# Final RMSNorm tail: mean by a full-width matmul, gains applied early, rstd as a spread row tile

A Trainium2 kernel in Tile, reviewed for correctness before it was run.

## The reference

~~~python
import math
import jax, jax.numpy as jnp
from jax import lax
import numpy as np
D_MODEL = 1024
BATCH = 1
SEQ = 512
DEPTH = 1
HEAD_DIM = 64
N_DIFF_HEADS = (D_MODEL // 2) // (2 * HEAD_DIM)
N_DIL_HEADS = (D_MODEL // 2) // HEAD_DIM
DIFF_WIDTH = N_DIFF_HEADS * 2 * HEAD_DIM
DIL_WIDTH = N_DIL_HEADS * HEAD_DIM
MIX_WIDTH = DIFF_WIDTH + DIL_WIDTH
D_FF = 256 * ((8 * D_MODEL // 3 + 255) // 256)
DILATED_CONFIGS = ((128, 1), (512, 4), (2048, 16))
NUM_BUCKETS = 32
MAX_DISTANCE = 2048
N_BIAS_COLS = 2 * N_DIFF_HEADS + N_DIL_HEADS
Q_BLOCK = 128
EPS = 1e-6
kernel_name = 'hybrid_diffattn_dilated_macaron'
def rmsnorm(x, g):
    x32 = x.astype(jnp.float32)
    y = x32 * lax.rsqrt(jnp.mean(x32 * x32, axis=-1, keepdims=True) + EPS)
    return (y * g.astype(jnp.float32)).astype(x.dtype)
def swiglu(x, w_gate, w_up, w_down):
    return (jax.nn.silu(x @ w_gate) * (x @ w_up)) @ w_down
def t5_bucket(dist):
    n = jnp.maximum(dist, 0)
    max_exact = NUM_BUCKETS // 2
    nf = jnp.maximum(n, 1).astype(jnp.float32)
    large = max_exact + (jnp.log(nf / max_exact) / math.log(MAX_DISTANCE / max_exact)
                         * (NUM_BUCKETS - max_exact)).astype(jnp.int32)
    large = jnp.minimum(large, NUM_BUCKETS - 1)
    return jnp.where(n < max_exact, n, large)
def lambda_init(layer):
    return 0.8 - 0.6 * math.exp(-0.3 * layer)
def diff_attention(q, k, v, lam, bias_table):
    B, H, _, S, Dh = q.shape
    nb = S // Q_BLOCK
    scale = Dh ** -0.5
    k_pos = jnp.arange(S)
    q_blocks = q.reshape(B, H, 2, nb, Q_BLOCK, Dh).transpose(3, 0, 1, 2, 4, 5)
    v32 = v.astype(jnp.float32)
    table = bias_table.astype(jnp.float32)
    def one_block(args):
        q_blk, start = args
        s = jnp.einsum('bhmqd,bhmkd->bhmqk', q_blk, k).astype(jnp.float32) * scale
        dist = (start + jnp.arange(Q_BLOCK))[:, None] - k_pos[None, :]
        bias = table[t5_bucket(dist)].transpose(2, 0, 1).reshape(H, 2, Q_BLOCK, S)
        s = jnp.where(dist >= 0, s + bias, -jnp.inf)
        p = jax.nn.softmax(s, axis=-1)
        a = p[:, :, 0] - lam * p[:, :, 1]
        return jnp.einsum('bhqk,bhkd->bhqd', a, v32)
    out = lax.map(one_block, (q_blocks, jnp.arange(nb) * Q_BLOCK))
    return out.transpose(1, 2, 0, 3, 4).reshape(B, H, S, 2 * Dh)
def dilated_branch(q, k, v, window, dil, bias_table):
    B, H, S, Dh = q.shape
    W = window // dil
    Ld = S // dil
    nb = -(-Ld // W)
    Lp = nb * W
    scale = Dh ** -0.5
    def regroup(t):
        t = t.reshape(B, H, Ld, dil, Dh).transpose(0, 1, 3, 2, 4)
        t = jnp.pad(t, ((0, 0), (0, 0), (0, 0), (0, Lp - Ld), (0, 0)))
        return t.reshape(B, H, dil, nb, W, Dh)
    def with_prev(t):
        prev = jnp.pad(t, ((0, 0), (0, 0), (0, 0), (1, 0), (0, 0), (0, 0)))[:, :, :, :nb]
        return jnp.concatenate([prev, t], axis=4)
    qg = regroup(q)
    kw = with_prev(regroup(k))
    vw = with_prev(regroup(v))
    s = jnp.einsum('bhrnqd,bhrnkd->bhrnqk', qg, kw).astype(jnp.float32) * scale
    a_idx = jnp.arange(W)[:, None]
    c_idx = jnp.arange(2 * W)[None, :]
    dist = a_idx + W - c_idx
    key_idx = jnp.arange(nb)[:, None, None] * W - W + c_idx[None]
    valid = ((dist >= 0) & (dist <= W))[None] & (key_idx >= 0)
    bias = bias_table.astype(jnp.float32)[t5_bucket(dist * dil)].transpose(2, 0, 1)
    s = jnp.where(valid, s + bias[None, :, None, None], -jnp.inf)
    m = jnp.max(s, axis=-1)
    e = jnp.exp(s - m[..., None])
    l = jnp.sum(e, axis=-1)
    o = jnp.einsum('bhrnqk,bhrnkd->bhrnqd', e, vw.astype(jnp.float32)) / l[..., None]
    def restore(t):
        tail = t.shape[5:]
        t = t.reshape((B, H, dil, Lp) + tail)[:, :, :, :Ld]
        t = jnp.moveaxis(t, 2, 3)
        return t.reshape((B, H, S) + tail)
    return restore(o), restore(m), restore(l)
def dilated_attention(q, k, v, bias_table):
    outs = [dilated_branch(q, k, v, w, d, bias_table) for (w, d) in DILATED_CONFIGS]
    m_all = jnp.stack([br[1] for br in outs])
    l_all = jnp.stack([br[2] for br in outs])
    o_all = jnp.stack([br[0] for br in outs])
    wts = l_all * jnp.exp(m_all - jnp.max(m_all, axis=0, keepdims=True))
    wts = wts / jnp.sum(wts, axis=0, keepdims=True)
    return jnp.sum(wts[..., None] * o_all, axis=0)
def token_mixer(h, w_in, w_out, lq1, lk1, lq2, lk2, subln_gain, rel_bias, layer):
    B, S, _ = h.shape
    proj = h @ w_in
    qa, ka, va, qb, kb, vb = jnp.split(
        proj, [DIFF_WIDTH, 2 * DIFF_WIDTH, 3 * DIFF_WIDTH,
               3 * DIFF_WIDTH + DIL_WIDTH, 3 * DIFF_WIDTH + 2 * DIL_WIDTH], axis=-1)
    qa = qa.reshape(B, S, N_DIFF_HEADS, 2, HEAD_DIM).transpose(0, 2, 3, 1, 4)
    ka = ka.reshape(B, S, N_DIFF_HEADS, 2, HEAD_DIM).transpose(0, 2, 3, 1, 4)
    va = va.reshape(B, S, N_DIFF_HEADS, 2 * HEAD_DIM).transpose(0, 2, 1, 3)
    lam0 = lambda_init(layer)
    f32 = jnp.float32
    lam = (jnp.exp(jnp.sum(lq1.astype(f32) * lk1.astype(f32)))
           - jnp.exp(jnp.sum(lq2.astype(f32) * lk2.astype(f32))) + lam0)
    oa = diff_attention(qa, ka, va, lam, rel_bias[:, :2 * N_DIFF_HEADS])
    oa = rmsnorm(oa, subln_gain) * (1.0 - lam0)
    oa = oa.transpose(0, 2, 1, 3).reshape(B, S, DIFF_WIDTH)
    qb = qb.reshape(B, S, N_DIL_HEADS, HEAD_DIM).transpose(0, 2, 1, 3)
    kb = kb.reshape(B, S, N_DIL_HEADS, HEAD_DIM).transpose(0, 2, 1, 3)
    vb = vb.reshape(B, S, N_DIL_HEADS, HEAD_DIM).transpose(0, 2, 1, 3)
    ob = dilated_attention(qb, kb, vb, rel_bias[:, 2 * N_DIFF_HEADS:])
    ob = ob.transpose(0, 2, 1, 3).reshape(B, S, DIL_WIDTH)
    mixed = jnp.concatenate([oa, ob], axis=-1).astype(h.dtype)
    return mixed @ w_out
def setup_inputs(seed: int = 0) -> dict:
    key = jax.random.key(seed)
    ks = jax.random.split(key, 20)
    f32 = jnp.float32
    nrm = lambda k, shape, scale: jax.random.normal(k, shape, f32) * scale
    gain = lambda k, shape: 1.0 + 0.05 * jax.random.normal(k, shape, f32)
    return {
        'x': jax.random.normal(ks[0], (BATCH, SEQ, D_MODEL), f32),
        'ffn1_norm': gain(ks[1], (DEPTH, D_MODEL)),
        'ffn1_w_gate': nrm(ks[2], (DEPTH, D_MODEL, D_FF), D_MODEL ** -0.5),
        'ffn1_w_up': nrm(ks[3], (DEPTH, D_MODEL, D_FF), D_MODEL ** -0.5),
        'ffn1_w_down': nrm(ks[4], (DEPTH, D_FF, D_MODEL), D_FF ** -0.5),
        'mix_norm': gain(ks[5], (DEPTH, D_MODEL)),
        'w_in': nrm(ks[6], (DEPTH, D_MODEL, 3 * MIX_WIDTH), D_MODEL ** -0.5),
        'lambda_q1': nrm(ks[7], (DEPTH, HEAD_DIM), 0.1),
        'lambda_k1': nrm(ks[8], (DEPTH, HEAD_DIM), 0.1),
        'lambda_q2': nrm(ks[9], (DEPTH, HEAD_DIM), 0.1),
        'lambda_k2': nrm(ks[10], (DEPTH, HEAD_DIM), 0.1),
        'subln_gain': gain(ks[11], (DEPTH, 2 * HEAD_DIM)),
        'w_out': nrm(ks[12], (DEPTH, MIX_WIDTH, D_MODEL), MIX_WIDTH ** -0.5),
        'ffn2_norm': gain(ks[13], (DEPTH, D_MODEL)),
        'ffn2_w_gate': nrm(ks[14], (DEPTH, D_MODEL, D_FF), D_MODEL ** -0.5),
        'ffn2_w_up': nrm(ks[15], (DEPTH, D_MODEL, D_FF), D_MODEL ** -0.5),
        'ffn2_w_down': nrm(ks[16], (DEPTH, D_FF, D_MODEL), D_FF ** -0.5),
        'rel_bias': nrm(ks[17], (NUM_BUCKETS, N_BIAS_COLS), 0.3),
        'final_norm': gain(ks[18], (D_MODEL,)),
    }
def reference(x, ffn1_norm, ffn1_w_gate, ffn1_w_up, ffn1_w_down, mix_norm, w_in,
              lambda_q1, lambda_k1, lambda_q2, lambda_k2, subln_gain, w_out,
              ffn2_norm, ffn2_w_gate, ffn2_w_up, ffn2_w_down, rel_bias, final_norm):
    for layer in range(DEPTH):
        x = x + 0.5 * swiglu(rmsnorm(x, ffn1_norm[layer]),
                             ffn1_w_gate[layer], ffn1_w_up[layer], ffn1_w_down[layer])
        x = x + token_mixer(rmsnorm(x, mix_norm[layer]), w_in[layer], w_out[layer],
                            lambda_q1[layer], lambda_k1[layer], lambda_q2[layer], lambda_k2[layer],
                            subln_gain[layer], rel_bias, layer)
        x = x + 0.5 * swiglu(rmsnorm(x, ffn2_norm[layer]),
                             ffn2_w_gate[layer], ffn2_w_up[layer], ffn2_w_down[layer])
    return rmsnorm(x, final_norm)
_drawn_inputs = setup_inputs
def setup_inputs(seed=0):
    import zlib
    import numpy as np
    out = dict(_drawn_inputs(seed))
    spreads = {}
    factors = {'lambda_k1': 25.056,
     'lambda_q2': 27.944,
     'lambda_k2': 42.028,
     'ffn2_norm': 3.125,
     'lambda_q1': 8.0,
     'mix_norm': 3.91}
    for name, (base, spread) in spreads.items():
        noise = np.random.default_rng([zlib.crc32(name.encode()), seed]).standard_normal(out[name].shape)
        drawn = base * np.exp(spread * noise) if base else spread * noise
        out[name] = __import__('jax').numpy.asarray(drawn.astype(out[name].dtype))
    for name, factor in factors.items():
        out[name] = (out[name] * factor).astype(out[name].dtype)
    return out
~~~

## The kernel before

This version passed the check below.

Parts that the change does not touch are left out, as marked.

~~~python
import heapq
import math
from contextlib import ExitStack
import numpy as np
import concourse.bacc as _bacc
import concourse.bass as bass
import concourse.tile as _tile
from concourse import mybir
from concourse._compat import with_exitstack
from concourse.bass_utils import run_bass_kernel_spmd as _run
from concourse.masks import make_identity
F32 = mybir.dt.float32
F32R = mybir.dt.float32r
I32 = mybir.dt.int32
AF = mybir.ActivationFunctionType
ALU = mybir.AluOpType
AX = mybir.AxisListType
P = 128
S = 512
D = 1024
FF = 2816
KD = D // P
JF = FF // P
HD = 64
NQ = S // P
EPS = 1e-6
LAM0 = 0.8 - 0.6 * math.exp(-0.3 * 0)
NB = 32
MAXD = 2048
RL = 640
BIG = 1.0e30
LAM_MAX = 1.0e30
WARM = 7
DIRECT = (0, 7)
EARLY = (5, 3)
PAIRED = (6, 4)
PLAIN = 6
SEVEN = (("a11", "w", "b11"), ("s3", "z", "t3"), ("s2", "x", "t2"), ("a12", "w", "b21"),
         ("s1", "y", "t1"), ("a22", "x", "t4"), ("s4", "y", "b22"))
PAIR_SLOTS = ((6, 7, 16, 17, 18, 19, 20), (28, 29, 30, 31, 32, 33, 21),
              (34, 35, 36, 37, 38, 39, 40), (41, 42, 12, 13, 43, 14, 15))
GROUP_SUMS = ((8, 9), (10, 11))
STEP, PLAIN_STEP, HALF_STEP = 1410, 4080, 2130
HS = S // 2
ODD = 8
F32_MAX = 3.4028234e38
PSUM = bass.MemoryType.PSUM
DRAM = bass.MemoryType.DRAM
OFF = [0, 128, 384, 768]
@with_exitstack
def tile_macaron(ctx: ExitStack, tc, xs, xT, wf, wgu1, wst1, wd1, wdg1, wqk, wv, wo, wgu2, wst2, wd2,
                 wdg2, lams, relb, onehot, addc, out):
    nc = tc.nc
    V, A, G, T = nc.vector, nc.scalar, nc.gpsimd, nc.tensor
    ctx.enter_context(tc.manual_schedule(engines={mybir.EngineType.PE}))
    cp = ctx.enter_context(tc.tile_pool(name="cp", bufs=1))
    sl = ctx.enter_context(tc.tile_pool(name="sl", bufs=1))
    tp = ctx.enter_context(tc.tile_pool(name="tp", bufs=2))
    wp = ctx.enter_context(tc.tile_pool(name="wp", bufs=3))
    sp = ctx.enter_context(tc.tile_pool(name="sp", bufs=4))
    pp = ctx.enter_context(tc.tile_pool(name="pp", bufs=4, space=PSUM))
    dp = ctx.enter_context(tc.tile_pool(name="dp", bufs=1, space=DRAM))
    def slot(i, nm, dt=F32):
        return sl.tile([P, S], dt, tag=f"slot{i}", name=nm)
    def mm_bank(nm):
        return pp.tile([P, S], F32, tag="mm", name=nm, bufs=4)
    cp.tile([P, 96], F32, tag="pad", name="pad")
    xh = [cp.tile([P, S], F32R, tag=f"xh{k}", name=f"xh{k}") for k in range(KD)]
    xl = [cp.tile([P, S], F32R, tag=f"xl{k}", name=f"xl{k}") for k in range(KD)]
    sq = cp.tile([P, S], F32, tag="sq", name="sq")
    ones_m = cp.tile([P, P], F32, tag="ones", name="ones_m")
    ident = cp.tile([P, P], F32, tag="ident", name="ident")
    x = [None] + [cp.tile([P, S], F32, tag=f"x{k}", name=f"x{k}")[:] for k in range(1, KD)]
    x0 = sp.tile([P, S + 4 * KD + 1], F32, tag="x0", name="x0", bufs=1)
    sm = x0[:, S:]
    x[0] = x0[:, :S]
    w_all = wp.tile([P, 6 * 1024 + ODD], F32R, tag="w", name="w", bufs=1)
# ... lines 78 to 82 left out
    def load_w(src, nm, n=1024, shift=0):
        raw = wp.tile([P, 1024], F32, tag="raw", name=f"raw_{nm}")
        nc.sync.dma_start(raw[:, :n], src)
        return (raw, *w_place(shift))
    def split_w(raw, h, l, a, b):
        A.copy(h[:, a:b], raw[:, a:b])
        V.tensor_tensor(l[:, a:b], raw[:, a:b], h[:, a:b].bitcast(F32), op=ALU.subtract)
    def get_w(src, nm, n=1024, shift=0):
        raw, h, l = load_w(src, nm, n, shift)
        split_w(raw, h, l, 0, n)
        return h, l
    def mm3(po, wh, wl, mh, ml, first, last, on=False):
        T.matmul(po, wh, mh, start=first, stop=False, skip_group_check=on)
        T.matmul(po, wh, ml, start=False, stop=False, skip_group_check=on)
# ... lines 97 to 110 left out
    def square_x(k):
        if k == 0:
            A.activation(sq[:], x[k], AF.Square)
        else:
            t = tp.tile([P, S], F32, tag="ob", name=f"sqt{k}")
            A.activation(t[:], x[k], AF.Square)
            G.tensor_tensor(sq[:], sq[:], t[:], op=ALU.add)
    def rsqrt_steps(v, n, nm):
        yi = sp.tile([P, n], I32, tag=f"yi{n}", name=f"yi_{nm}")
        t = sp.tile([P, n], F32, tag=f"yt{n}", name=f"yt_{nm}")
# ... lines 121 to 134 left out
    def rstd(nm, res):
        def means():
            ps = pp.tile([P, S], F32, tag="s", name=f"st_{nm}", bufs=2)
# ... lines 138 to 140 left out
            v = sp.tile([P, NQ], F32, tag="nv", name=f"nv_{nm}")
            V.tensor_scalar_add(v[:], ps[:, :NQ], EPS)
            y = rsqrt_small(v[:], NQ, nm)
            col = res["col"] = sp.tile([P, NQ], F32, tag="rcol", name=f"rcol_{nm}")
            V.tensor_copy(col[:], y)
            dg = res["dg"] = tp.tile([P, S], F32, tag="ptb", name=f"dg_{nm}")
            for i in range(NQ):
                V.tensor_scalar_mul(dg[:, i * P:(i + 1) * P], ident[:], col[:, i:i + 1])
        def spread():
            pb = pp.tile([P, S], F32, tag="s", name=f"bc_{nm}", bufs=2)
            T.matmul(pb[:], ones_m[:], res["dg"][:], start=True, stop=True)
            bc = res["bc"] = cp.tile([P, S], F32, tag="rbc", name=f"rbc_{nm}")
            V.tensor_copy(bc[:], pb[:])
        return means, spread
    def ffn(wgu, wst, wd, wdg, n0, n1, norm, early, res, nm, hooks, ended, first=None,
# ... lines 156 to 164 left out
        def gate(j, pg, pu):
            t1 = tp.tile([P, S], F32, tag="ptb", name=f"t1{nm}{j}")
            if j < n0:
# ... lines 168 to 170 left out
                t2 = tp.tile([P, S], F32, tag="ob", name=f"t2{nm}{j}")
# ... lines 172 to 185 left out
        def t_places():
            rows = [tp.tile([P, 5 * HS], F32R, tag=f"pr{p % 2}", name=f"tt{nm}{p}")
                    for p in range(4)]
            more = tp.tile([P, 12 * HS], F32R, tag="tx", name=f"tx{nm}", bufs=1)
# ... lines 190 to 214 left out
        def up(j):
            wh, wl = up_w[j]
            pu = ups[j] = pp.tile([P, S], F32, tag="t", name=f"pu{nm}{j}", bufs=2)
# ... lines 218 to 268 left out
        def load(u):
            raws[u] = []
            whole = [wd[u[1]]] if u[0] in "pl" else [rows(u)[0], rows(u)[1][:, 512:]]
            for a in whole:
                t = wp.tile([P, 1024], F32, tag="raw", name=f"raw{len(raws[u])}{nm}{u[0]}")
# ... lines 274 to 283 left out
        def total(t):
            u, o = ops[t]
            r0 = raws[u][0]
            if o[0] == "s2":
                s2 = second[u] = tp.tile([P, S], F32, tag="ob", name=f"s2{nm}{t}")[:]
# ... lines 289 to 323 left out
        def run(until):
            while events and events[0][0] <= until:
                _, _, _, f, a = heapq.heappop(events)
                f(*a)
        def add(o, a, b):
            V.tensor_tensor(o, a, b, op=ALU.add)
        def mul(o, a, b):
# ... lines 331 to 335 left out
        def product(t):
# ... lines 337 to 349 left out
            if t == begin[u]:
                made[u] = {}
                for b, tag in zip("wxyz", bank_tags(u)):
                    made[u][b] = pp.tile([P, S], F32, tag=tag, name=f"p{b}{u[0]}{nm}{t}",
# ... lines 354 to 382 left out
        def pair_step(t, u, o, banks):
# ... lines 384 to 386 left out
            def silu(r, c, p, scale=1.0):
                if r not in g.setdefault(j, {}):
                    g[j][r] = tp.tile([P, S], F32, tag="ptb", name=f"g{r}{nm}{j}")
# ... lines 390 to 392 left out
            if o == "s3":
                put(t, A.copy, p7, pz)
            elif u[0] == "g":
                if o == "a12":
                    if j == n1:
                        put(t, silu, 0, left, pw)
                        put(t + STEP, times_up, 0, left)
                    else:
                        at(t + STEP, 2, silu, 0, left, pw)
                elif o == "s1":
                    put(t, add, res["bc"][:, right], py, p7)
                elif o == "a22":
                    put(t, add, p7, px, p7)
                    put(t + STEP * (j > n1), silu, 1, slice(0, S), res["bc"][:], -1.0)
                elif o == "s4":
                    put(t, silu, 0, right, py)
                    if j == n1:
                        put(t, times_up, 1, slice(0, S))
                        put(t + STEP, times_up, 0, right)
                        kept(j, t, t - 2 * STEP, t + STEP)
            else:
                g0, g1 = g[j][0], g[j][1]
                if o == "a12":
                    put(t, mul, g0[:, left], pw, g0[:, left])
                elif o == "s1":
                    put(t, add, sq[:, right], py, p7)
                elif o == "a22":
                    put(t, add, sq[:, left], px, p7)
                    put(t, stt, g1[:], sq[:], -1.0, g1[:], ALU.mult)
                elif o == "s4":
                    put(t, mul, g0[:, right], py, g0[:, right])
                    kept(j, t - STEP, t - 3 * STEP, t)
        def kept(j, t1, t0, t2):
# ... lines 426 to 430 left out
            def parts(t, h, l, a):
                put(t, cast, h, a)
                put(t + STEP, rest, l, a, h)
            if j < PLAIN:
                for r, t in ((1, t1), (0, t2)):
                    h = ah[j + r] = slot(j + r, f"ah{nm}{j + r}", F32R)
                    l = al[j + r] = slot(JF + j + r, f"al{nm}{j + r}", F32R)
                    parts(t + STEP, h[:], l[:], g[j][r][:])
                return
            places = [lambda n=n, i=i: slot(i, f"h{n}{nm}{j}", F32R)
                      for n, i in enumerate(PAIR_SLOTS[(j - PLAIN) // 2 % 4])]
            t = {}
            def b11():
# ... lines 444 to 481 left out
        def down_step(t, u, o, banks):
# ... lines 483 to 486 left out
            if o == "s3":
                put(t, A.copy, p7, pz)
                for c in (left, right):
                    put(t + STEP, stt, x1_[:, c], p7, -0.5, x1_[:, c], ALU.add)
            elif o == "a12":
                put(t, stt, x0_[:, left], pw, 0.5, x0_[:, left], ALU.add)
            elif o == "s1":
                put(t, stt, x1_[:, right], py, -0.5, x1_[:, right], ALU.add)
            elif o == "a22":
                put(t, stt, x1_[:, left], px, -0.5, x1_[:, left], ALU.add)
            else:
                put(t, stt, x0_[:, right], py, 0.5, x0_[:, right], ALU.add)
            if group == 1 and o in ("a22", "s4") and (last is None or m < KD - 2):
                ended(m + (o == "a22"), t, put)
        def pipeline():
            seen = {}
            for t, (u, o) in enumerate(ops):
                if o[0] in ("p", "l"):
                    at(starts[t] - 2 * PLAIN_STEP, 1, load, u)
                    at(starts[t] - 3 * STEP, 3, high, t)
                    at(starts[t] - 2 * STEP, 2.5, low, t)
                elif o[0] != "r":
                    if t == begin[u]:
                        if u != units[0]:
# ... lines 511 to 513 left out
                            seen[s0] = u
                            if u == ("g", PLAIN + 10):
                                time += STEP
                            at(time, 1, weight_sums, u)
# ... lines 518 to 522 left out
                at(starts[t], 4, product, t)
            if bias is not None:
                at(starts[begin["p", plain]], 5, bias[0])
                at(starts[begin["d", 1, 0] + 2], 5, bias[1])
            up_weights(n1 + 1)
            for i in range(2):
# ... lines 529 to 532 left out
        j0 = 0
        if first is not None:
            j0 = 2
            due += first
# ... lines 537 to 544 left out
        for j in range(j0, n1):
            if j == n0:
                order.enter_context(tc.manual_schedule(engines={mybir.EngineType.SP,
                                                                mybir.EngineType.Pool}))
            mv = (eh, el) if j < n0 else (xh, xl)
            if j == 2 and first is not None:
                pg, pu = [pp.tile([P, S], F32, tag="t", name=f"p{c}{nm}2", bufs=2) for c in "gu"]
            else:
                pg = mm_bank(f"pg{nm}{j}")
                pu = mm_bank(f"pu{nm}{j}")
            for hf in range(2):
                wh, wl = get_w(wgu[j, hf], f"gu{nm}{j}_{hf}")
                for kk in range(4):
                    k = hf * 4 + kk
                    for c, pt in ((0, pg), (1, pu)):
                        o = kk * 256 + c * P
                        mm3(pt[:], wh[:, o:o + P], wl[:, o:o + P], mv[0][k][:], mv[1][k][:],
                            k == 0, k == KD - 1)
                    if (j, k) in hooks:
                        hooks[j, k]()
                        while due and "bc" in res:
                            gate(*due.pop(0))
                    if (j, k) == (n1 - 1, 5):
                        up_weights(n1)
                    prepared(j, k)
                    if (j, k) == (n0, 0):
                        weight_sums(units[0])
            due.append((j, pg, pu))
            while due and "bc" in res:
                gate(*due.pop(0))
        with order, tc.manual_schedule(engines={mybir.EngineType.DVE, mybir.EngineType.Activation}):
            pipeline()
    G.memset(ones_m[:], 1.0)
    ones_d = sp.tile([P, 1], F32, tag="onesd", name="ones_d", bufs=1)
    G.memset(ones_d[:], 1.0 / D)
    one = sp.tile([P, 1], F32, tag="one", name="one", bufs=1)
    A.copy(one[:], ones_d[:])
    warm = pp.tile([P, S], F32, tag="s", name="warm", bufs=2)
    for i in range(WARM):
        T.matmul(warm[:, :P], ones_m[:], ones_m[:], start=True, stop=True)
    heads = [[mm_bank(f"p{c}a{j}") for c in "gu"] for j in range(2)]
    sqts = {}
    early = early_x("a")
    def add_square(k):
        V.tensor_tensor(sq[:], sq[:], sqts[k][:], op=ALU.add)
    with tc.manual_schedule(engines={mybir.EngineType.DVE, mybir.EngineType.Activation}):
        for t in range(4):
            raw = wp.tile([P, 1024], F32, tag="raw", name=f"raw_f{t}")
            h, l = w_place()
            for kk in range(2):
                k = 2 * t + kk
                if k == 0:
                    nc.sync.dma_start(x0[:], xs)
                else:
                    nc.sync.dma_start(x[k], xT[(k - 1) * P:k * P, :])
                pieces = [(0, 256), (256, 512)] if k == 0 else [(kk * 512, kk * 512 + 512)]
                for c0, c1 in pieces:
                    nc.sync.dma_start(raw[:, c0:c1], wf[t, :, c0:c1])
                split_x(k, 0, early[0][k], early[1][k], k == 0)
                for c0, c1 in pieces:
                    split_w(raw, h, l, c0, c1)
                if k == 0:
                    square_x(0)
                else:
                    sqts[k] = slot(4 + k, f"sqt{k}")
                    A.activation(sqts[k][:], x[k], AF.Square)
                if k > 1:
                    add_square(k - 1)
                for j in range(2):
# ... lines 614 to 618 left out
    firsts = [(j, *heads[j]) for j in range(2)]
    make_identity(nc, ident)
    dt_ = dp.tile([16, RL], F32, name="bias_rows")
    bias_in = []
    def bias_load():
        oh = tp.tile([P, 1280], F32, tag="pr0", name="oh")[:NB, :RL]
        nc.gpsimd.dma_start(oh, onehot)
        rb = sp.tile([NB, 16], F32, tag="rb", name="rb", bufs=1)
        nc.gpsimd.dma_start(rb[:], relb)
        ac = tp.tile([P, 1280], F32, tag="pr1", name="ac")[:16, :RL]
        nc.gpsimd.dma_start(ac, addc)
        bias_in.extend([oh, rb, ac])
    def bias_rows():
        oh, rb, ac = bias_in
        bv = tp.tile([P, 1280], F32, tag="pr0", name="bv")[:16, :RL]
        for c0 in (0, 320):
            pb = pp.tile([P, S], F32, tag="s", name=f"pbias{c0}", bufs=2)
            T.matmul(pb[:16, :320], rb[:], oh[:, c0:c0 + 320], start=True, stop=True)
            V.tensor_tensor(bv[:, c0:c0 + 320], ac[:, c0:c0 + 320], pb[:16, :320],
                            op=ALU.subtract)
        nc.gpsimd.dma_start(dt_[:], bv)
    def strip(h, i):
        b = slot(8 + i, f"strip{h}")
        ap = dt_[h:h + 1, :]
        nc.sync.dma_start(b[:], bass.AP(tensor=ap.tensor, offset=ap.offset,
                                        ap=[[1, P], [1, S]]))
        return b
    n1 = {}
    means, spread = rstd("n1", n1)
    means()
    def squared(m, t, put):
        if m == 1:
            put(t + STEP, A.activation, sq[:], x[m], AF.Square)
            return
        sqt = {}
        def square():
            sqt[0] = tp.tile([P, S], F32, tag="ptb", name=f"sqd{m}")
            A.activation(sqt[0][:], x[m], AF.Square)
        put(t + STEP, square)
        put(t + 2 * STEP, lambda: V.tensor_tensor(sq[:], sq[:], sqt[0][:], op=ALU.add))
    def to_mixer(m, t, put):
        g = gain(1, m)
        put(t + STEP, lambda: A.activation(xh[m][:], x[m], AF.Copy, scale=g))
        squared(m, t, put)
        put(t + 2 * STEP, lambda: V.scalar_tensor_tensor(xl[m][:], x[m], g, xh[m][:].bitcast(F32),
                                                  op0=ALU.mult, op1=ALU.subtract))
    ffn(wgu1, wst1, wd1, wdg1, EARLY[0], PAIRED[0], 0, early, n1, "a", {(2, 2): spread}, to_mixer,
        firsts, (bias_load, bias_rows))
    lt = tp.tile([P, S], F32, tag="ob", name="lt")[:, :4 * HD].rearrange("p (a d) -> p a d", a=4)
    nc.gpsimd.dma_start(lt.rearrange("p a d -> p (a d)"), lams.to_broadcast([P, 4 * HD]))
    lp = tp.tile([P, S], F32, tag="ob", name="lp")[:, :2 * HD].rearrange("p (a d) -> p a d", a=2)
    V.tensor_tensor(lp, lt[:, 0:2, :], lt[:, 2:4, :], op=ALU.mult)
    ls = sp.tile([P, 2], F32, tag="lme", name="ls", bufs=1)
    V.reduce_sum(ls[:], lp, axis=AX.X)
    A.activation(ls[:], ls[:], AF.Exp)
    nlam = sp.tile([P, 1], F32, tag="nlam", name="nlam", bufs=1)
    V.tensor_tensor(nlam[:], ls[:, 1:2], ls[:, 0:1], op=ALU.subtract)
    V.tensor_scalar_add(nlam[:], nlam[:], -LAM0)
    keep = sp.tile([P, 1], F32, tag="keep", name="keep", bufs=1)
    V.tensor_tensor(keep[:], nlam[:], nlam[:], op=ALU.subtract)
    V.tensor_scalar(nlam[:], nlam[:], LAM_MAX, -LAM_MAX, op0=ALU.min, op1=ALU.max)
    V.tensor_tensor(nlam[:], nlam[:], keep[:], op=ALU.add)
    kap = sp.tile([P, 1], F32, tag="kap", name="kap", bufs=1)
    V.tensor_scalar_mul(kap[:], nlam[:], -1.0)
    V.tensor_tensor(kap[:], kap[:], nlam[:], op=ALU.max)
    V.tensor_scalar_max(kap[:], kap[:], 1.0)
    V.reciprocal(kap[:], kap[:])
    kap_eps = sp.tile([P, 1], F32, tag="kape", name="kap_eps", bufs=1)
    V.tensor_scalar(kap_eps[:], kap[:], EPS, kap[:], op0=ALU.mult, op1=ALU.mult)
    kap_top = sp.tile([P, 1], F32, tag="kapt", name="kap_top", bufs=1)
    V.tensor_scalar(kap_top[:], kap[:], F32_MAX, kap[:], op0=ALU.mult, op1=ALU.mult)
    sub8 = sp.tile([P, 1], F32, tag="sub8", name="sub8", bufs=1)
    V.tensor_scalar_mul(sub8[:], sm[:, 4 * KD:4 * KD + 1], 1.0 - LAM0)
    plan = ["q0", "v0", "q1", "v1", "q2", "q3", "q4", "v2", "q5", "q6", "v3", "q7"]
    v_end = [8 * plan.index(f"v{u // 2}") + 8 for u in range(8)]
# ... lines 694 to 697 left out
    held = {}
    def unit(src, nm):
        units.append((src, nm))
        return len(units) - 1
    loaded, ready, later = {}, {}, []
    def load(n):
        if n < len(units) and n not in loaded:
            loaded[n] = load_w(*units[n])
            ready[n] = loaded[n][1:]
# ... lines 707 to 727 left out
    def v_chunks(qr):
# ... lines 729 to 731 left out
        def chunk(c):
# ... lines 733 to 735 left out
            if kh == 0:
                st["ps"] = mm_bank(f"pv{qr}{i}")
            po = st["ps"][:, :256]
            wh, wl = ready[us[kh]]
            xs = slice(i * P, (i + 1) * P)
            for k in range(4 * kh, 4 * kh + 4):
                o = (k % 4) * 256
                T.matmul(po, xh[k][:, xs], wh[:, o:o + 256], start=k == 0, stop=False)
                T.matmul(po, xl[k][:, xs], wh[:, o:o + 256], start=False, stop=False)
                T.matmul(po, xh[k][:, xs], wl[:, o:o + 256], start=False, stop=k == KD - 1)
            if kh == 1:
                if hf == 0:
                    vt[vi, i] = slot(vi * 4 + i, f"v{vi}{i}")
                A.activation(vt[vi, i][:, hf * 256:hf * 256 + 256], po, AF.Copy,
                             scale=held["col"][:, i:i + 1])
            if c == 7:
                ahead(us[1])
        return [lambda c=c: chunk(c) for c in range(2 * NQ)]
    qk = {}
    lo, hi = slice(0, 64), slice(64, 128)
    def qk_chunks(u):
        us = [unit(wqk[u, hf], f"qk{u}{hf}") for hf in range(2)]
        st = {}
        def chunk(k):
# ... lines 760 to 763 left out
            for c, pt in ((0, st["pq"]), (1, st["pk"])):
                o = (k % 4) * 256 + c * P
                mm3(pt[:], wh[:, o:o + P], wl[:, o:o + P], xh[k][:], xl[k][:],
                    k == 0, k == KD - 1)
        def tiles():
# ... lines 769 to 816 left out
    def attention(u, s):
        diff = u < 4
        st = {}
        def begin():
            st["b"] = [strip(2 * u + m, (u % 2) * 2 + m) for m in range(2)]
            st["pr"] = [tp.tile([P, 1280], F32, tag=f"pr{m}", name=f"pr{u}{m}") for m in range(2)]
            for n in ("mx", "ls", "rl"):
                st[n] = sp.tile([P, 2, NQ], F32, tag=n, name=f"{n}{u}")
            for n in ("cc", "cs", "ss"):
                st[n] = sp.tile([P, NQ], F32, tag=n, name=f"{n}{u}")
        def score(m, i):
# ... lines 828 to 831 left out
            ps = pp.tile([P, S], F32, tag="s", name=f"sc{u}{m}{i}", bufs=2)
            qi = slice(i * P, (i + 1) * P)
            T.matmul(ps[:, :n], qs[:, qi], ks[:, :n], start=True, stop=False)
            T.matmul(ps[:, :n], qs[:, qi], ls[:, :n], start=False, stop=True)
            pi = st["pr"][m][:, OFF[i]:OFF[i] + w]
            V.tensor_tensor_reduce(out=pi, in0=ps[:, :w], in1=st["b"][m][:, w - 1::-1],
                                   op0=ALU.add, op1=ALU.min, scale=1.0, scalar=3.0e38,
                                   accum_out=st["mx"][:, m, i:i + 1])
            A.activation(pi, pi, AF.Exp, scale=-1.0, bias=st["mx"][:, m, i:i + 1],
                         accum_out=st["ls"][:, m, i:i + 1])
        def combine(i):
            V.reciprocal(st["rl"][:, :, i:i + 1], st["ls"][:, :, i:i + 1])
            if diff:
                c = st["cc"][:, i:i + 1]
                V.scalar_tensor_tensor(c, st["ls"][:, 0, i:i + 1], nlam[:],
                                       st["rl"][:, 1, i:i + 1], op0=ALU.mult, op1=ALU.mult)
                ri = slice(OFF[i], OFF[i] + (i + 1) * P)
                p0, p1 = st["pr"]
                V.scalar_tensor_tensor(p0[:, ri], p1[:, ri], c, p0[:, ri],
                                       op0=ALU.mult, op1=ALU.add)
        def turn(m, i):
            w = (i + 1) * P
            pt = pp.tile([P, S], F32, tag="t", name=f"pt{u}{m}{i}", bufs=2)
            for k in range(i + 1):
                T.transpose(pt[:, k * P:(k + 1) * P],
                            st["pr"][m][:, OFF[i] + k * P:OFF[i] + (k + 1) * P], ident[:])
            ptb = tp.tile([P, S], F32, tag="ptb", name=f"ptb{u}{m}{i}", bufs=2)
            A.copy(ptb[:, :w], pt[:, :w])
            st["ptb", m, i] = ptb
        def values(m, i):
            if "po" not in st:
                st["po"] = mm_bank(f"po{u}")
                st["po3"] = st["po"][:].rearrange("p (i d) -> p i d", i=NQ)
            d0, dn = (0, P) if diff else (m * HD, HD)
            fo = (u % 4) * P
            for k in range(i + 1):
                T.matmul(st["po3"][:, i, d0:d0 + dn], st["ptb", m, i][:, k * P:(k + 1) * P],
                         vt[u // 4, k][:, fo + d0:fo + d0 + dn], start=k == 0, stop=k == i)
        def squares():
            ob_ = tp.tile([P, S], F32, tag="ob", name=f"ob{u}")
            ob = st["ob"] = ob_[:].rearrange("p (i d) -> p i d", i=NQ)
            if diff:
                V.tensor_scalar_mul(st["cs"][:], st["rl"][:, 0, :], kap[:])
                for i in range(NQ):
                    A.activation(ob[:, i, :], st["po3"][:, i, :], AF.Square,
                                 scale=st["cs"][:, i:i + 1], accum_out=st["ss"][:, i:i + 1])
        def mean():
            f = st["f"] = sp.tile([P, NQ, 1], F32, tag="f", name=f"f{u}")
            f2 = st["f2"] = f[:].rearrange("p i o -> p (i o)")
            ss = st["ss"]
            V.scalar_tensor_tensor(f2, ss[:], kap_top[:], st["cs"][:], op0=ALU.is_le, op1=ALU.mult)
            V.tensor_scalar(ss[:], ss[:], 1.0 / P, kap_eps[:], op0=ALU.mult, op1=ALU.add)
            st["y"], st["rs"] = rsqrt_steps(ss[:], NQ, f"a{u}")
        def scale(a=0, b=NQ):
            po3, ob = st["po3"][:, a:b], st["ob"][:, a:b]
            if diff:
                V.tensor_tensor(st["f2"], st["f2"], st["y"], op=ALU.mult)
                V.tensor_tensor(ob, po3, st["f"][:, a:b].to_broadcast([P, b - a, P]), op=ALU.mult)
            else:
                for m in range(2):
                    r = st["rl"][:, m, a:b].rearrange("p (i o) -> p i o", o=1)
                    V.tensor_tensor(ob[:, :, m * HD:(m + 1) * HD],
                                    po3[:, :, m * HD:(m + 1) * HD],
                                    r.to_broadcast([P, b - a, HD]), op=ALU.mult)
        def finish():
            ot = pp.tile([P, S], F32, tag="t", name=f"ot{u}", bufs=2)
            for i in range(NQ):
                T.transpose(ot[:, i * P:(i + 1) * P], st["ob"][:, i, :], ident[:])
            h = mh[u] = slot(12 + 2 * u, f"mh{u}", F32R)
            l = ml[u] = slot(13 + 2 * u, f"ml{u}", F32R)
            if diff:
                A.activation(h[:], ot[:], AF.Copy, scale=sub8[:])
            else:
                A.copy(h[:], ot[:])
# ... lines 906 to 916 left out
        tv = max(s + (2 if quick else 5 if diff else 4), v_end[u])
        for i in range(NQ):
            for m in range(2):
                put(s + step * i + (0 if quick else m), 6, score, m, i)
# ... lines 921 to 930 left out
        if diff:
            put(e + 1, 7, mean)
            for j in range(4):
                put(e + 2 + j // 2, 8, lambda j=j: st["rs"][j]())
            e += 4
        if quick:
            put(e - 1, 13, scale, 0, NQ - 1)
            put(e, 9, scale, NQ - 1, NQ)
        else:
            put(e, 7, scale)
        put(e + (0 if quick else 2), 11 if quick else 3, finish)
        put(e + (0 if quick else 3), 12 if quick else 8, finish_low)
# ... lines 943 to 946 left out
    WO = 3
# ... lines 948 to 963 left out
    chunks += [lambda m=m: wo_mm(m, [KD - 2]) for m in range(WO)]
    means, spread = rstd("n2", held)
    put(3, 9, means)
    put(6, 9, spread)
    load(0)
    load(1)
    load(2)
    prep(0, True)
    prep(1, True)
    with tc.manual_schedule(engines={mybir.EngineType.PE, mybir.EngineType.DVE,
                                     mybir.EngineType.Activation}):
        lows = []
        for t in range(max(len(chunks), max(at) + 1)):
# ... lines 977 to 981 left out
                chunks[t]()
            for r, f, a in evs:
                if r >= 10:
                    f(*a)
            if lows:
                lows.pop(0)()
            if later:
                hi_, lo_ = later.pop(0)
                hi_()
                lows.append(lo_)
        assert not later
        for f in lows:
            f()
    def wo_end(m):
        V.tensor_tensor(x[m], wo_ps[m][:], x[m], op=ALU.add)
        split_x(m, 2, early[0][m], early[1][m])
        square_x(m)
    early = early_x("b")
    for m in range(WO):
        wo_mm(m, [KD - 1])
    prep(wo_units[WO], True)
    for m in range(WO):
        wo_end(m)
    for m in range(WO, KD):
        if m > WO:
            prep(wo_units[m], True)
        wo_ps[m] = mm_bank(f"pwo{m}")
        wo_mm(m, range(KD))
        wo_end(m)
    eps = sp.tile([P, 1], F32, tag="eps", name="eps", bufs=1)
    G.memset(eps[:], EPS)
    root = sp.tile([P, 1], F32, tag="root", name="root", bufs=1)
    fin = {}
    def last(t, m, o, k, put):
        hh = int(o == "r")
        c = slice(hh * HS, (hh + 1) * HS)
        if k == PLAIN:
            q = fin.setdefault("sq", {})
            if m not in q:
                q[m] = slot(8 + m - (KD - 2), f"sql{m}")
            put(t, A.activation, q[m][:, c], x[m][:, c], AF.Square)
            if m == KD - 2:
                put(t, lambda: V.tensor_tensor(sq[:, c], sq[:, c], q[m][:, c], op=ALU.add))
            if (o, m) == ("r", KD - 1):
                put(t, final_end)
        elif (o, m, k) == ("l", KD - 2, 0):
            A.activation(root[:], eps[:], AF.Sqrt)
        elif (o, m, k) == ("r", KD - 2, PLAIN - 2):
            final_means(0)
            final_rstd(0)
        elif (o, m, k) == ("r", KD - 1, PLAIN - 3):
            final_spread(0)
            final_out(0, range(1))
    def final_means(hh):
        ps = pp.tile([P, S], F32, tag="mm", name=f"st_n4{hh}", bufs=4)
        n = NQ // 2
        for i in range(n):
            c = slice((hh * n + i) * P, (hh * n + i + 1) * P)
            for q, src in enumerate((sq, fin["sq"][KD - 1])):
                T.matmul(ps[:, i:i + 1], src[:, c], ones_d[:, 0:1], start=q == 0, stop=q == 1)
        fin["ps", hh] = ps
    def final_rstd(hh):
        ps, n = fin["ps", hh], NQ // 2
        y = sp.tile([P, n], F32, tag="ly", name=f"ly{hh}")
        t = sp.tile([P, n], F32, tag="lt", name=f"lt{hh}")
        A.activation(y[:], ps[:, :n], AF.Sqrt, bias=eps[:])
        V.reciprocal(y[:], y[:])
        V.scalar_tensor_tensor(t[:], y[:], -0.5, y[:], op0=ALU.mult, op1=ALU.mult)
        V.scalar_tensor_tensor(t[:], ps[:, :n], EPS, t[:], op0=ALU.add, op1=ALU.mult)
        V.scalar_tensor_tensor(y[:], t[:], 1.5, y[:], op0=ALU.add, op1=ALU.mult)
        dg = fin["dg", hh] = tp.tile([P, S], F32, tag="ptb", name=f"dgl{hh}")
        for i in range(n):
            V.tensor_scalar_mul(dg[:, i * P:(i + 1) * P], ident[:], y[:, i:i + 1])
    def final_spread(hh):
        pb = fin["pb", hh] = pp.tile([P, S], F32, tag="mm", name=f"bcl{hh}", bufs=4)
        T.matmul(pb[:, :HS], ones_m[:], fin["dg", hh][:, :HS], start=True, stop=True)
    def final_out(hh, pairs):
        c = slice(hh * HS, (hh + 1) * HS)
        pb = fin["pb", hh]
        for g2 in pairs:
            y = cp.tile([P, S], F32, tag=f"xh{hh * 4 + g2}", name=f"y{hh}{g2}")
            y2 = y[:].rearrange("p (m q) -> p m q", m=2)
            for j in range(2):
                m = 2 * g2 + j
                V.scalar_tensor_tensor(y2[:, j, :], x[m][:, c], sm[:, 3 * KD + m:3 * KD + m + 1],
                                       pb[:, :HS], op0=ALU.mult, op1=ALU.mult)
                if hh == 1 and g2 == KD // 2 - 1:
                    nc.sync.dma_start(out[m * P:(m + 1) * P, c], y2[:, j, :])
            if hh == 0 or g2 < KD // 2 - 1:
                nc.sync.dma_start(
                    out[2 * g2 * P:(2 * g2 + 2) * P, c].rearrange("(m p) q -> p m q", p=P), y2)
    def final_end():
        final_means(1)
        final_out(0, range(1, 3))
        final_rstd(1)
        final_spread(1)
        final_out(0, range(3, 4))
        final_out(1, range(4))
    n3 = {}
    means, spread = rstd("n3", n3)
    ffn(wgu2, wst2, wd2, wdg2, EARLY[1], PAIRED[1], 2, early, n3, "b",
        {(0, 4): means, (0, 7): spread}, squared, last=last)
_INS = ["xs", "xT", "wf", "wgu1", "wst1", "wd1", "wdg1", "wqk", "wv", "wo", "wgu2", "wst2", "wd2", "wdg2",
        "lams", "relb", "onehot", "addc"]
_OUT_SHAPE = [D, S]
def _bucket(n):
    n = np.maximum(n, 0)
    ex = NB // 2
    nf = np.maximum(n, 1).astype(np.float32)
    large = ex + (np.log(nf / np.float32(ex)) / np.float32(math.log(MAXD / ex))
                  * np.float32(NB - ex)).astype(np.int32)
    large = np.minimum(large, NB - 1)
    return np.where(n < ex, n, large)
def _shape_constants():
    d = np.arange(RL) - (P - 1)
    b = _bucket(d)
    ok = (d >= 0) & (d < S)
    onehot = ((np.arange(NB)[:, None] == b[None, :]) & ok[None, :]).astype(np.float32)
    mult = ((d <= 128) * 1 + (d % 4 == 0) * 1 + (d % 16 == 0) * 1) * ok
    addc = np.zeros((16, RL), np.float32)
    addc[:8] = np.where(ok, 0.0, BIG)
    addc[8:] = np.where(mult > 0, -np.log(np.maximum(mult, 1)), BIG)
    return onehot, addc
def kernel(x, ffn1_norm, ffn1_w_gate, ffn1_w_up, ffn1_w_down, mix_norm, w_in,
           lambda_q1, lambda_k1, lambda_q2, lambda_k2, subln_gain, w_out,
           ffn2_norm, ffn2_w_gate, ffn2_w_up, ffn2_w_down, rel_bias, final_norm):
    a = np.asarray
    def pair_tiles(l, r):
        n = l.shape[1] // P
        t = np.stack([a(l).reshape(2, 4, P, n, P), a(r).reshape(2, 4, P, n, P)], axis=0)
        return np.ascontiguousarray(t.transpose(4, 1, 3, 2, 0, 5)).reshape(n, 2, P, 1024)
    def col_tiles(w):
        k = w.shape[0] // P
        n = w.shape[1] // P
        return np.ascontiguousarray(a(w).reshape(k, P, n, P).transpose(2, 1, 0, 3)).reshape(n, P, k * P)
# ... lines 1117 to 1120 left out
    def group_tiles(w):
        t = w[:, :, PLAIN * P:].reshape(KD, P, 2, 4, 2, P)
        return np.ascontiguousarray(t.transpose(2, 0, 1, 4, 3, 5)).reshape(2, KD, P, 8 * P)
    wi = a(w_in[0])
# ... lines 1125 to 1137 left out
    arrays = {
# ... lines 1139 to 1142 left out
        "wst1": block_tiles(ffn1_w_gate[0], ffn1_w_up[0], PAIRED[0]),
        "wd1": np.ascontiguousarray(wd1[:, :, :PLAIN * P]),
        "wdg1": group_tiles(wd1),
        "wqk": wqk,
# ... lines 1147 to 1149 left out
        "wst2": block_tiles(ffn2_w_gate[0], ffn2_w_up[0], PAIRED[1]),
        "wd2": np.ascontiguousarray(wd2[:, :, :PLAIN * P]),
        "wdg2": group_tiles(wd2),
        "lams": np.ascontiguousarray(lams),
# ... lines 1154 to 1159 left out
    args = [nc.dram_tensor(n + "_dram", arrays[n].shape, mybir.dt.from_np(arrays[n].dtype),
                           kind="ExternalInput").ap() for n in _INS]
    args.append(nc.dram_tensor("out_0_dram", _OUT_SHAPE, F32, kind="ExternalOutput").ap())
# ... lines 1163 to 1167 left out
~~~

## The change

The change shortens the end of the kernel, where the last RMSNorm runs after the second feed-forward block. A 128x128 matrix filled with 1/D makes one accumulating matmul deliver the mean square already spread over all partitions. The diagonal build and second broadcast matmul therefore go away, and rstd is computed directly on a [128, 256] half. The final gain is applied on ScalarE as each x block finishes, so the tail has only one broadcast multiply and one DMA per pair of blocks.

~~~diff
--- before.py
+++ after.py
@@ -576,8 +576,10 @@
             pipeline()
     G.memset(ones_m[:], 1.0)
     ones_d = sp.tile([P, 1], F32, tag="onesd", name="ones_d", bufs=1)
     G.memset(ones_d[:], 1.0 / D)
+    mean_m = cp.tile([P, P], F32, tag="mean", name="mean_m")
+    G.memset(mean_m[:], 1.0 / D)
     one = sp.tile([P, 1], F32, tag="one", name="one", bufs=1)
     A.copy(one[:], ones_d[:])
     warm = pp.tile([P, S], F32, tag="s", name="warm", bufs=2)
     for i in range(WARM):
@@ -1011,77 +1013,73 @@
     eps = sp.tile([P, 1], F32, tag="eps", name="eps", bufs=1)
     G.memset(eps[:], EPS)
     root = sp.tile([P, 1], F32, tag="root", name="root", bufs=1)
     fin = {}
+    def half(hh):
+        return slice(hh * HS, (hh + 1) * HS)
+    def gained(m, hh):
+        g2 = m // 2
+        if (hh, g2) not in fin:
+            fin[hh, g2] = cp.tile([P, S], F32, tag=f"xh{hh * 4 + g2}", name=f"y{hh}{g2}")
+        A.activation(fin[hh, g2][:, half(m % 2)], x[m][:, half(hh)], AF.Copy,
+                     scale=sm[:, 3 * KD + m:3 * KD + m + 1])
+    def both_gained(m, t, put):
+        squared(m, t, put)
+        for hh in range(2):
+            put(t + 2 * STEP, gained, m, hh)
     def last(t, m, o, k, put):
         hh = int(o == "r")
-        c = slice(hh * HS, (hh + 1) * HS)
+        c = half(hh)
         if k == PLAIN:
             q = fin.setdefault("sq", {})
             if m not in q:
                 q[m] = slot(8 + m - (KD - 2), f"sql{m}")
             put(t, A.activation, q[m][:, c], x[m][:, c], AF.Square)
+            put(t, gained, m, hh)
             if m == KD - 2:
                 put(t, lambda: V.tensor_tensor(sq[:, c], sq[:, c], q[m][:, c], op=ALU.add))
             if (o, m) == ("r", KD - 1):
                 put(t, final_end)
         elif (o, m, k) == ("l", KD - 2, 0):
             A.activation(root[:], eps[:], AF.Sqrt)
-        elif (o, m, k) == ("r", KD - 2, PLAIN - 2):
-            final_means(0)
+        elif (o, m, k) == ("r", KD - 2, PLAIN - 3):
+            final_mean(0, 0)
+            final_mean(0, 1)
+        elif (o, m, k) == ("r", KD - 1, 0):
             final_rstd(0)
-        elif (o, m, k) == ("r", KD - 1, PLAIN - 3):
-            final_spread(0)
             final_out(0, range(1))
-    def final_means(hh):
-        ps = pp.tile([P, S], F32, tag="mm", name=f"st_n4{hh}", bufs=4)
-        n = NQ // 2
-        for i in range(n):
-            c = slice((hh * n + i) * P, (hh * n + i + 1) * P)
-            for q, src in enumerate((sq, fin["sq"][KD - 1])):
-                T.matmul(ps[:, i:i + 1], src[:, c], ones_d[:, 0:1], start=q == 0, stop=q == 1)
-        fin["ps", hh] = ps
+    def final_mean(hh, i):
+        if i == 0:
+            fin["ps", hh] = pp.tile([P, S], F32, tag="mm", name=f"st_n4{hh}", bufs=4)[:, :HS]
+        T.matmul(fin["ps", hh], mean_m[:], (sq, fin["sq"][KD - 1])[i][:, half(hh)],
+                 start=i == 0, stop=i == 1)
     def final_rstd(hh):
-        ps, n = fin["ps", hh], NQ // 2
-        y = sp.tile([P, n], F32, tag="ly", name=f"ly{hh}")
-        t = sp.tile([P, n], F32, tag="lt", name=f"lt{hh}")
-        A.activation(y[:], ps[:, :n], AF.Sqrt, bias=eps[:])
-        V.reciprocal(y[:], y[:])
-        V.scalar_tensor_tensor(t[:], y[:], -0.5, y[:], op0=ALU.mult, op1=ALU.mult)
-        V.scalar_tensor_tensor(t[:], ps[:, :n], EPS, t[:], op0=ALU.add, op1=ALU.mult)
-        V.scalar_tensor_tensor(y[:], t[:], 1.5, y[:], op0=ALU.add, op1=ALU.mult)
-        dg = fin["dg", hh] = tp.tile([P, S], F32, tag="ptb", name=f"dgl{hh}")
-        for i in range(n):
-            V.tensor_scalar_mul(dg[:, i * P:(i + 1) * P], ident[:], y[:, i:i + 1])
-    def final_spread(hh):
-        pb = fin["pb", hh] = pp.tile([P, S], F32, tag="mm", name=f"bcl{hh}", bufs=4)
-        T.matmul(pb[:, :HS], ones_m[:], fin["dg", hh][:, :HS], start=True, stop=True)
+        ps = fin["ps", hh]
+        y, t = (slot(10 + i, f"r{i}{hh}")[:, :HS] for i in range(2))
+        A.activation(y, ps, AF.Sqrt, bias=eps[:])
+        V.reciprocal(y, y)
+        V.scalar_tensor_tensor(t, y, -0.5, y, op0=ALU.mult, op1=ALU.mult)
+        V.scalar_tensor_tensor(t, ps, EPS, t, op0=ALU.add, op1=ALU.mult)
+        V.scalar_tensor_tensor(y, t, 1.5, y, op0=ALU.add, op1=ALU.mult)
+        fin["y", hh] = y
     def final_out(hh, pairs):
-        c = slice(hh * HS, (hh + 1) * HS)
-        pb = fin["pb", hh]
         for g2 in pairs:
-            y = cp.tile([P, S], F32, tag=f"xh{hh * 4 + g2}", name=f"y{hh}{g2}")
-            y2 = y[:].rearrange("p (m q) -> p m q", m=2)
-            for j in range(2):
-                m = 2 * g2 + j
-                V.scalar_tensor_tensor(y2[:, j, :], x[m][:, c], sm[:, 3 * KD + m:3 * KD + m + 1],
-                                       pb[:, :HS], op0=ALU.mult, op1=ALU.mult)
-                if hh == 1 and g2 == KD // 2 - 1:
-                    nc.sync.dma_start(out[m * P:(m + 1) * P, c], y2[:, j, :])
-            if hh == 0 or g2 < KD // 2 - 1:
-                nc.sync.dma_start(
-                    out[2 * g2 * P:(2 * g2 + 2) * P, c].rearrange("(m p) q -> p m q", p=P), y2)
+            y2 = fin[hh, g2][:].rearrange("p (m q) -> p m q", m=2)
+            r = fin["y", hh].rearrange("p (o q) -> p o q", o=1).to_broadcast([P, 2, HS])
+            V.tensor_tensor(y2, y2, r, op=ALU.mult)
+            nc.sync.dma_start(
+                out[2 * g2 * P:(2 * g2 + 2) * P, half(hh)].rearrange("(m p) q -> p m q", p=P), y2)
     def final_end():
-        final_means(1)
+        final_mean(1, 0)
+        final_mean(1, 1)
         final_out(0, range(1, 3))
         final_rstd(1)
-        final_spread(1)
         final_out(0, range(3, 4))
         final_out(1, range(4))
     n3 = {}
     means, spread = rstd("n3", n3)
     ffn(wgu2, wst2, wd2, wdg2, EARLY[1], PAIRED[1], 2, early, n3, "b",
-        {(0, 4): means, (0, 7): spread}, squared, last=last)
+        {(0, 4): means, (0, 7): spread}, both_gained, last=last)
 _INS = ["xs", "xT", "wf", "wgu1", "wst1", "wd1", "wdg1", "wqk", "wv", "wo", "wgu2", "wst2", "wd2", "wdg2",
         "lams", "relb", "onehot", "addc"]
 _OUT_SHAPE = [D, S]
 def _bucket(n):
~~~

## The check

The check is the build for the chip, then a run in the instruction-level simulator with its race detector on. The run must end, and the outputs must be finite and agree with the reference within bounds. The ways it can end:

A. it passes
B. a data race: two accesses to the same memory (SBUF, PSUM or DRAM) that nothing orders, a PSUM bank conflict among them
C. a semaphore race: a wait that different increments can meet, or an increment or clear that is not ordered with a wait and can change what the wait sees
D. deadlock or hang: instructions wait on each other for ever, whether the build finds the cycle, the simulator stops, or the run times out
E. NaN or inf turns up in an output or on the way
F. wrong values: finite, but they differ from the reference by more than the check allows
G. a read of memory that was never written or still holds another tile's data, or an access out of bounds
H. the build refuses the kernel: no space, an operand or instruction that the hardware rules do not allow, or a check of the builder such as low-precision accumulation
I. the chip stops the program with an error

## The review, before the run

**1. Slots 10 and 11 (highest risk).** `final_rstd` takes its two work tiles with `slot(10 + i, f"r{i}{hh}")`. The name depends on `hh`, but the tag depends only on `i`. Pool `sl` has `bufs=1`, so both halves' `y` share the one slot of tag `slot10`, and both `t` share `slot11`. Before, `y` and `t` came from `sp` with four buffers. The long-lived value was `pb`, in PSUM tag `mm` with four banks.

The readers of half 0's `y` are the multiplies of `final_out(0, ...)`, through `fin["y", hh]`. The order in `final_end` is:

- `final_out(0, range(1, 3))`: DVE reads r00.
- `final_rstd(1)`: ACT `A.activation(y, ps, AF.Sqrt, ...)` makes the first write of r01, which needs slot10. DVE `V.reciprocal(y, y)` and three more DVE operations follow.
- `final_out(0, range(3, 4))`: DVE reads r00 again.

r00 is released only after its last accessor, the `V.tensor_tensor(y2, y2, r, ...)` for g2=3. The first write of r01 waits for that release. `V.reciprocal` on r01 waits for that write.

The g2=3 multiply stands behind the reciprocal on DVE. `pipeline()` runs under `manual_schedule(engines={DVE, Activation})`, so the multiply cannot be moved ahead.

The cycle is: ACT sqrt(r01), then release of r00, then DVE multiply g2=3, then DVE reciprocal(r01), then back to ACT sqrt(r01). One slot, two live tiles and a fixed order leave no way out. `slot11` has no such problem, because r10's last reader is inside `final_rstd(0)`.

**2. Slots 10/11 against `GROUP_SUMS`.** They are presumably freed by the last Strassen down unit, before the l/r products of blocks 6 and 7. The old code already reused 8 and 9 at that stage. This is plausible, but those lines are not shown.

**3. Output tiles in `xh{hh*4+g2}`.** They are now first written by `gained`, during group 1's down units for g2 = 0 to 2 and from `last`, after those units, for g2=3. Group 1's down products need all of that group's gate and up products, which are the last readers of `xh`. The eight tags map one to one onto (hh, g2), so no two outputs share a slot. Safe.

**4. `gained` against updates of x.** `both_gained` puts it at `t + 2 * STEP`, after the residual updates at `t` or earlier. In `last` it sits beside the square of the same half. Both halves of each y tile are written before `final_out` reads them: m=6 fills `half(0)` and m=7 fills `half(1)` of g2=3. Safe.

**5. Means.** `mean_m` is 1/D everywhere, so `mean_m.T @ sq` plus the same product with `fin["sq"][KD - 1]` gives the mean on every partition. The output is 256 fp32, half a bank, with start on the first matmul and stop on the second. Half 0's mean moves from k=4 to k=3 of the r product of block 6. It still follows the l product of block 7, but the margin for emitting that square is smaller. Some doubt remains there.

**6. PSUM.** Two `mm` tiles replace four, and each DVE instruction in `final_rstd` has at most one PSUM tensor input. Safe.

**7. Numerics.** The Newton step is unchanged: t = -0.5·y²·(ps+EPS), then y·(t+1.5). Applying the gain first does not reorder the product, which was already (x·gain)·rstd. Safe.

**8. Space and shapes.** `mean_m` adds 512 bytes per partition, and the small `ly`/`lt` tiles go away. The broadcast [P, 1, 256] to [P, 2, 256] matches `y2`. The memory margin is not visible but the growth is small.

The place that deserves the least trust is `final_rstd(1)` standing before `final_out(0, range(3, 4))` with one buffer for `y`. The cycle should appear as a slot deadlock when the kernel is built. Per-half slots, or moving that `final_out` ahead of `final_rstd(1)`, would break it.

Chances: A 5%, B 1%, C 1%, D 86%, E 1%, F 1%, G 2%, H 3%, I 0%.

Forecast: D.

## The result

The version deadlocked.

~~~text
DeadlockException: Deadlock detected!
Tile r01_10601 (needed by I-10603, InstActivation from kernel.py::1058) is waiting for a slot of tag 'slot10' of pool 'sl' (bufs=1); all of that tag's slots are held by r00_10567.
If the tiles on a line above must be live at the same time, raise bufs= for their tag or give some of them another tag.
  line 1161, in kernel: with _tile.TileContext(nc) as tc:
~~~

## The repair

A later version passed the same check. Against the failing version:

~~~diff
--- before.py
+++ after.py
@@ -1048,19 +1048,19 @@
             final_rstd(0)
             final_out(0, range(1))
     def final_mean(hh, i):
         if i == 0:
             fin["ps", hh] = pp.tile([P, S], F32, tag="mm", name=f"st_n4{hh}", bufs=4)[:, :HS]
         T.matmul(fin["ps", hh], mean_m[:], (sq, fin["sq"][KD - 1])[i][:, half(hh)],
                  start=i == 0, stop=i == 1)
     def final_rstd(hh):
         ps = fin["ps", hh]
-        y, t = (slot(10 + i, f"r{i}{hh}")[:, :HS] for i in range(2))
+        y, t = (slot(i + hh, f"r{i}{hh}")[:, :HS] for i in (10, 12))
         A.activation(y, ps, AF.Sqrt, bias=eps[:])
         V.reciprocal(y, y)
         V.scalar_tensor_tensor(t, y, -0.5, y, op0=ALU.mult, op1=ALU.mult)
         V.scalar_tensor_tensor(t, ps, EPS, t, op0=ALU.add, op1=ALU.mult)
         V.scalar_tensor_tensor(y, t, 1.5, y, op0=ALU.add, op1=ALU.mult)
         fin["y", hh] = y
     def final_out(hh, pairs):
         for g2 in pairs:
             y2 = fin[hh, g2][:].rearrange("p (m q) -> p m q", m=2)
~~~

## Why

**The fault.** `final_rstd` now takes its work tiles with `slot(10 + i, f"r{i}{hh}")`. The name carries `hh`, but the tag carries only `i`. Pool `sl` is opened with `bufs=1`, so r00 and r01, the `y` tiles of half 0 and half 1, share the single slot of tag `slot10`.

`y` is not scratch. `fin["y", hh] = y` keeps it, and every `V.tensor_tensor(y2, y2, r, op=ALU.mult)` in `final_out(hh, ...)` reads it. r00 lives until the last of half 0's four pairs is multiplied.

**Code order.**
1. The holder comes first. `final_rstd(0)` writes r00, and `final_out(0, range(1))` reads it, both called from `last`.
2. In `final_end`, `final_out(0, range(1, 3))` reads r00 for pairs 1 and 2.
3. `final_rstd(1)` comes next. Its `A.activation(y, ps, AF.Sqrt, bias=eps[:])` is the first write of r01, so this instruction needs the slot. The waiter named in the message is an `InstActivation` that needs `r01_10601`, which fits it.
4. `final_out(0, range(3, 4))` follows and holds the last read of r00.

**The cycle.** The square root on ScalarE cannot start until r00 is released. That release waits for the VectorE multiply of pair 3. VectorE has `V.reciprocal(y, y)` on r01 earlier in code order, and that instruction waits for the square root.

`pipeline()` runs under `tc.manual_schedule(engines={mybir.EngineType.DVE, mybir.EngineType.Activation})`, so the multiply may not pass the reciprocal. The message reports one edge of this ring: r01 waits for `slot10` of pool `sl`, held by `r00_10567`. The other edges come from reading the code.

In the old code the same call order worked. Its `y` and `t` were short-lived tiles of pool `sp` with four buffers. The value that lived across `final_rstd(1)` was `pb`, a PSUM tile of tag `mm` with `bufs=4`.

**The repair.** One line changes: `slot(i + hh, f"r{i}{hh}")` with `i in (10, 12)`. Half 0's `y` is in slot10 and half 1's in slot11. Half 1's square root no longer needs r00's slot, so the ring has no closing edge. This is a cure: the two tiles that must be live together get separate storage, and no order or check is relaxed.

The same line moves `t` to slots 12 and 13. Sharing slot11 between the two `t` tiles caused no deadlock, because half 0's `t` is last read inside `final_rstd(0)`. Half 1's `t` had to leave slot11 once half 1's `y` took it, since both are live in one call. Half 0's `t` moves only because the formula is uniform.

Nothing else differs in the repaired version. `mean_m`, `gained`, `both_gained`, the merged multiply and DMA, and the moved call points in `last` are therefore not the cause.

**Not settled.** Calling `final_out(0, range(3, 4))` before `final_rstd(1)` should also open the ring, since r00 would then have its last read first (not run). What slots 10 to 13 held earlier is partly in lines left out. The repaired version's pass shows they can be obtained there.

## On a chip

Here the build stops, so no program reaches a chip. A program with these same waits would hang, because ScalarE would wait for VectorE's last read of r00 while VectorE waits for ScalarE's write of r01; this rests on the code and on the Trainium skill's "Debugging Trainium Hangs", which lists an unsatisfiable set of dependencies as a cause of hangs. Dropping the slot wait instead would let half 1 overwrite the rstd that half 0's last pair still needs.

## The review in hindsight

The review named the cause, the tag and the two tiles, and chose the right letter. The deciding step was to follow `y` beyond the function that writes it: "The readers of half 0's `y` are the multiplies of `final_out(0, ...)`, through `fin["y", hh]`." It then laid those reads against `final_end` and found one after the first write of r01.

It also checked that the multiply could not be moved forward, by citing the fixed order on VectorE and ScalarE. Without that step the shared slot alone would not prove a deadlock. It correctly cleared `slot11` by finding where half 0's `t` is last read, and the repaired version's single changed line agrees with its other clearances.

One small flaw is in the wording. The cycle is given as a list joined by "then", starting "ACT sqrt(r01), then release of r00". That is a chain of what waits on what, and it can be misread as an order in time.

## What to carry to other kernels

When a value moves from one pool to another, compare how many copies the old and new tags allow, and list every reader of the value, including those reached through a dictionary. Where a tag is passed, a tile name that carries the loop or half index gives no extra slot; the pool, the tag and `bufs` decide how many there are. With one slot and the engines' order fixed by hand, check whether the last read of the old tile stands, on its own engine, behind the first write of the new one or behind anything that waits for that write; if it does, the waits close a ring.
